# A change to a kernel

A Trainium2 kernel in Tile. Each change is traced through the code before it is run; then its result is given, and at the end why.

## The inputs

From the reference program:

~~~python
D_MODEL = 1024
BATCH = 1
SEQ = 1024
DEPTH = 1
PLE_DIM = 256
NORM_EPS = 1e-6
S5_WIDTH = 512
S5_GROUP = 16
S5_GROUPS = S5_WIDTH // S5_GROUP
S5_STATE = 64
S5_DT_MIN = 1e-3
S5_DT_MAX = 1e-1
LRU_WIDTH = 1280
LRU_HEADS = 10
LRU_HEAD_DIM = LRU_WIDTH // LRU_HEADS
LRU_C = 8.0
CONV_WIDTH = 4
IN_SPLITS = (
    S5_WIDTH,
    2 * S5_WIDTH,
    2 * S5_WIDTH + LRU_WIDTH,
    2 * S5_WIDTH + 2 * LRU_WIDTH,
    2 * S5_WIDTH + 2 * LRU_WIDTH + D_MODEL,
)
IN_COLS = 2 * S5_WIDTH + 2 * LRU_WIDTH + 2 * D_MODEL
kernel_name = 'hybrid_s5_rglru_gated_parallel'
~~~

The reference program's inputs, by name, type and shape:

~~~text
x: float32 [1, 1024, 1024]
p: float32 [1, 1, 1024, 256]
g_pre: float32 [1, 1024]
w_in: float32 [1, 1024, 5632]
s5_a_re: float32 [1, 32, 64]
s5_a_im: float32 [1, 32, 64]
s5_log_dt: float32 [1, 32]
s5_b_re: float32 [1, 32, 64, 16]
s5_b_im: float32 [1, 32, 64, 16]
s5_c_re: float32 [1, 32, 16, 64]
s5_c_im: float32 [1, 32, 16, 64]
s5_d: float32 [1, 512]
w_glu: float32 [1, 512, 1024]
w_bs: float32 [1, 512, 1024]
conv_w: float32 [1, 4, 1280]
conv_b: float32 [1, 1280]
lru_w_a: float32 [1, 10, 128, 128]
lru_b_a: float32 [1, 1280]
lru_w_x: float32 [1, 10, 128, 128]
lru_b_x: float32 [1, 1280]
lru_lambda: float32 [1, 1280]
w_bl: float32 [1, 1280, 1024]
w_out: float32 [1, 1024, 1024]
g_post: float32 [1, 1024]
w_ple: float32 [1, 256, 1024]
w_ple_gate: float32 [1, 1024, 1024]
~~~

## The kernel

This version passes the check below. Parts that the changes do not touch are left out, as marked.

~~~python
import math
from contextlib import ExitStack
import concourse.bass as bass
import concourse.tile as tile
from concourse import mybir
from concourse._compat import with_exitstack
from concourse.masks import make_identity
F32 = mybir.dt.float32
F32R = mybir.dt.float32r
I32 = mybir.dt.int32
AF = mybir.ActivationFunctionType
ALU = mybir.AluOpType
PSUM = bass.MemoryType.PSUM
DRAM = bass.MemoryType.DRAM
P = 128
NT = 1024
HT = 512
ND = 8
NS = 4
NL = 10
# ... lines 21 to 29 left out
def weight_plan():
    blocks, quads = [], []
    def chunk(names):
        first = len(blocks)
        blocks.extend(names)
        return (first, len(names))
    def cut(c):
        for o in range(0, c[1], 4):
            quads.append(("plain", c, o, min(4, c[1] - o)))
    def col(name, m, ks):
        return [(name, k, m) for k in ks]
    def plain(names):
        for o in range(0, len(names), 8):
            cut(chunk(names[o:o + 8]))
    for m in range(0, ND, 2):
        plain(col("w_ple", m, range(2)) + col("w_ple", m + 1, range(2)))
    lo, hi = range(4), range(4, ND)
    plain(col("w_in", 0, lo) + col("w_in", 1, lo))
    plain(col("w_in", 2, lo) + col("w_in", 0, hi))
    plain(col("w_in", 1, hi) + col("w_in", 2, hi))
    plain(col("w_in", 3, range(ND)))
    for m in (*range(36, 44), *range(28, 36), 4, 5):
        plain(col("w_in", m, range(ND)))
    def gated(m, head):
        c = chunk(col("w_in", m, range(ND)))
        quads.append(("plain", c, 0, 4))
        if head >= 0:
            plain([("w_a", head, 0), ("w_x", head, 0)])
        quads.append(("plain", c, 4, 4))
    for m in range(NL):
        gated(8 + m, m - 1)
# ... lines 61 to 76 stand in the diff
        cut(chunk(col("w_out", m, ks) + col("w_out", m + 2, ks)))
    for m, ks in ((0, lo), (4, lo), (0, hi)):
        outs(m, ks)
    for m in range(0, ND, 2):
        c0, c1 = (chunk(col("w_out", m + i, range(ND))) for i in range(2))
        quads.extend((part, c0, c1, 4) for part in ("O2", "S3", "S1", "O4" if m else "S4"))
    for m, ks in ((1, hi), (5, hi), (4, hi)):
        outs(m, ks)
    cs = [chunk(col("w_ple_gate", m, range(ND))) for m in range(ND)]
    for h in range(2):
        if not h:
            for ks in (lo, hi):
                cut(chunk(col("w_ple_gate", 0, ks) + col("w_ple_gate", 1, ks)))
        for c in cs[0 if h else 2:]:
            cut(c)
    return blocks, quads
BLOCKS, QUADS = weight_plan()
FIRST = ("O2",)
def chunk_users():
    last, begun = {}, {}
    for i, q in enumerate(QUADS):
        for c in q[1:2] if q[0] == "plain" else q[1:3]:
            if q[0] in FIRST or q[0] == "plain" and q[2] == 0:
# ... lines 100 to 103 left out
class Weights:
# ... lines 105 to 107 left out
    def __init__(self, ctx, tc, src):
        self.nc = tc.nc
        self.src = src
        self.rawp = ctx.enter_context(tc.tile_pool(name="wraw", bufs=self.RAW))
        self.tmp = ctx.enter_context(tc.tile_pool(name="wtmp", bufs=1))
        self.ring = ctx.enter_context(tc.tile_pool(name="wring", bufs=self.RING))
# ... lines 114 to 122 left out
    def load(self, c):
        if c[1] == 2:
            t = self.tmp.tile([P, 2 * P], F32, tag="rawg", name=f"wraw{self.loads}")
# ... lines 126 to 128 left out
        self.nc.sync.dma_start(t[:, :c[1] * P], self.src[:, c[0] * P:(c[0] + c[1]) * P])
        return t
    def fetch(self, upto):
        while self.fetched <= min(upto, len(QUADS) - 1):
            q = QUADS[self.fetched]
            need = 2 if q[0] in FIRST else 1 if q[0] == "plain" and q[2] == 0 else 0
# ... lines 135 to 138 left out
            for c in q[1:1 + need]:
                live.append(LAST[self.fetched, c])
                self.raws[c] = self.load(c)
            self.fetched += 1
    def sum(self, upto):
        G = self.nc.gpsimd
        while len(self.ready) <= min(upto, len(QUADS) - 1):
# ... lines 146 to 149 left out
            if q[0] == "O2" and len(self.done) < i:
                return
            def add(name, a, b, op, into=None):
                if into is None:
                    s[name] = self.tmp.tile([P, HT], F32, tag=name, name=f"w{name}_{i}")
# ... lines 155 to 157 left out
            if q[0] == "plain":
                _, c, o, n = q
                self.ready.append((self.raws[c][:, o * P:(o + n) * P], n))
                continue
            if q[0] in FIRST:
                r0, r1 = (self.raws[c] for c in q[1:3])
                s.update(A11=r0[:, :HT], A12=r0[:, HT:], A21=r1[:, :HT], A22=r1[:, HT:])
            if q[0] == "O2":
                self.lows(i)
                add("S1", "A21", "A22", ALU.add)
                add("S2", "S1", "A11", ALU.subtract)
            if q[0] in ("S4", "O4"):
                add("S4", "A12", "S2", ALU.subtract, "S2")
            if q[0] == "S3":
                add("S3", "A11", "A21", ALU.subtract, "A21")
            self.ready.append((s[q[0].replace("O", "S")], 4))
    def make(self, upto):
        nc = self.nc
        while len(self.done) <= min(upto, len(QUADS) - 1):
            i = len(self.done)
            self.sum(i)
            src, n = self.ready[i]
            t = self.ring.tile([P, 2, 4, P], F32R, tag="q", name=f"wq{i}")
            hi = t[:, 0].rearrange("p b m -> p (b m)")[:, :n * P]
            lo = t[:, 1].rearrange("p b m -> p (b m)")[:, :n * P]
            nc.scalar.activation(hi, src, AF.Copy)
            q = QUADS[i]
            if q[0] == "plain" and BLOCKS[q[1][0]][0] in self.BY_DMA:
                nc.scalar.activation(lo, src, AF.Copy, scale=-1.0)
                nc.gpsimd.dma_start(lo.bitcast(F32), src, accum_op=ALU.add)
            else:
                self.owed.append((i, lo, src, hi))
            self.done.append(t)
    def lows(self, upto):
        while self.owed and self.owed[0][0] <= upto:
            _, lo, src, hi = self.owed.pop(0)
            self.nc.vector.tensor_tensor(lo, src, hi.bitcast(F32), ALU.subtract)
    def next(self):
        self.make(self.pos)
        self.lows(self.pos)
        t = self.done[self.pos]
        n = QUADS[self.pos][3]
        self.pos += 1
        return [(t[:, 0, b, :], t[:, 1, b, :]) for b in range(n)]
    def ahead(self, held=1):
        n = self.pos + self.RING - 1 - held
        self.make(n)
        self.lows(n - 1)
        self.fetch(n + 8)
        self.sum(n + 2)
@with_exitstack
def tile_hybrid_trunk(
    ctx: ExitStack,
    tc: tile.TileContext,
    x: bass.AP,
    p: bass.AP,
    w: bass.AP,
    cpar: bass.AP,
    spar: bass.AP,
    out: bass.AP,
):
    nc = tc.nc
    V, S, G, T = nc.vector, nc.scalar, nc.gpsimd, nc.tensor
    const = ctx.enter_context(tc.tile_pool(name="const", bufs=1))
    dram = ctx.enter_context(tc.tile_pool(name="dram", bufs=1, space=DRAM))
    px = ctx.enter_context(tc.tile_pool(name="px", bufs=2, space=PSUM))
    wide_ctx = ExitStack()
    pw2 = wide_ctx.enter_context(tc.tile_pool(name="pw2", bufs=3, space=PSUM))
    W = Weights(ctx, tc, w)
    pages = ctx.enter_context(tc.tile_pool(name="pages", bufs=1))
    page_pool = {i: pages for i in range(14)}
    def page(i, name, dt=F32R):
        return page_pool[i].tile([P, 2 * NT], dt, tag=f"pg{i}", name=name)
    ple_d = dram.tile([ND, P, NT], F32, name="ple_d")
    sgl_d = dram.tile([ND, P, NT], F32, name="sgl_d")
# ... lines 233 to 239 stand in the diff
        t = const.tile(shape, dt, name=name)
        if value is not None:
            V.memset(t, value)
        return t
    ones = cst([P, P], "ones", 1.0)
    ident = cst([P, P], "ident")
    make_identity(nc, ident)
    halfpi = cst([P, 1], "halfpi", math.pi / 2)
    cp_t = cst([P, sum(n for _, n in CPAR)], "cp_t")
    sp8 = cst([P, NL], "sp8")
    nsp8 = cst([P, NL], "nsp8")
    cp = {}
    o = 0
    for nm, n in CPAR:
        cp[nm] = cp_t[:, o:o + n]
        o += n
    gpre, gpost, conv_w, conv_b, b_a, b_x = (
        cp[n] for n in ("g_pre", "g_post", "conv_w", "conv_b", "b_a", "b_x"))
    HALF = [slice(0, HT), slice(HT, NT)]
    def split(hi, lo, src, eng=None):
        S.activation(hi, src, AF.Copy)
        (eng or V).tensor_tensor(lo, src, hi.bitcast(F32), ALU.subtract)
    def three(ps, wb, xb, start, stop, more=False):
        (wh, wl), (xh, xl) = wb, xb
        T.matmul(ps, wh, xh, start=start, stop=False, skip_group_check=more)
        T.matmul(ps, wh, xl, start=False, stop=False, skip_group_check=more)
# ... lines 266 to 272 stand in the diff
        for g in list(bg):
            if next(g, bg) is bg:
                bg.remove(g)
    def drain():
        while bg:
            tick()
    def plain(nk, rhs, name, halves=(0, 1), wblocks=None):
        ps = {h: bank(f"ps_{name}_{h}") for h in halves}
        k = 0
        while k < nk:
            if wblocks is None:
                W.ahead()
            for wb in (wblocks or W.next()):
                for h in halves:
                    three(ps[h], wb, rhs(k, h), k == 0, k == nk - 1)
                k += 1
            if wblocks is None:
                tick()
        return ps
    def two(nk, rhs, name, pre=lambda k: None, ps=None):
        if ps is None:
            ps = [[bank(f"ps_{name}{t}_{h}") for h in range(2)] for t in range(2)]
        for k0 in range(0, nk, 4):
            wb = W.next()
            if k0 + 4 <= nk:
                wb += W.next()
            n = len(wb) // 2
            for k in range(k0, k0 + n):
                pre(k)
                if k % 2 == 0:
                    W.ahead(2)
                for t in range(2):
                    for h in range(2):
                        three(ps[t][h], wb[t * n + k - k0], rhs(k, h), k == 0, k == nk - 1)
                tick()
        return ps
    def rows(rhs, name, nk=ND, between=lambda q: False):
        ps = wide(f"ps_{name}")
        k, held = 0, 1
        while k < nk:
            W.ahead(held)
            for wb in W.next():
                for h in range(2):
                    three(ps[:, HALF[h]], wb, rhs(k, h), k == 0, k == nk - 1)
                k += 1
                if k % 2 == 0:
                    tick()
            held = 1 + bool(between(k // 4 - 1))
        return ps
    def tok_rstd(v, ssqs, n, name, res, diag):
        nch = n // P
        ps = px.tile([P, HT], F32, tag="px", name=f"pst_{name}")
        for c in range(nch):
            for j, ssq in enumerate(ssqs):
# ... lines 327 to 330 left out
        V.tensor_scalar(var, ps[:, :nch], 1.0 / (ND * P), EPS, ALU.mult, ALU.add)
        S.activation(sd, var, AF.Sqrt)
# ... lines 333 to 341 left out
        for h in range(n // HT):
            pb = px.tile([P, HT], F32, tag="px", name=f"psb_{name}_{h}")
            for c in range(4):
                T.matmul(pb[:, c * P:(c + 1) * P], ones, diag[:, 4 * h + c, :], start=True, stop=True)
            res.append(pb)
        yield
    def pexp(take, src, n):
        x0, kf, q, e, m1 = (take(n) for _ in range(5))
        si = take(n).bitcast(I32)
        V.tensor_scalar(x0, src, -87.3, 89.0, ALU.max, ALU.min)
# ... lines 352 to 354 left out
        V.tensor_scalar(kf, kf, MAGIC, None, ALU.subtract)
# ... lines 356 to 370 left out
        V.tensor_scalar(q, sc, 0.5, None, ALU.subtract)
# ... lines 372 to 378 left out
    def weave(*gens):
        gens = list(gens)
        while gens:
            for g in list(gens):
                if next(g, weave) is weave:
                    gens.remove(g)
            yield
    def quarter(t):
        return t.rearrange("p (k n) -> p k n", n=HT)
    tc.swap_default_side()
    s5x = ExitStack()
    sk = s5x.enter_context(tc.tile_pool(name="sk", bufs=1))
    pctx = ExitStack()
    prob = pctx.enter_context(tc.tile_pool(name="prob", bufs=1))
    pro = pctx.enter_context(tc.tile_pool(name="pro", bufs=1))
    x_half = [pool.tile([P, 4, NT], F32, name=f"xt{i}") for i, pool in enumerate((pro, prob))]
    def xt(k, s=slice(0, NT)):
        return x_half[k // 4][:, k % 4, s]
    def two_rows(i, name, dt=F32):
        return page(i, name, dt).rearrange("p (k n) -> p k n", k=2)
# ... lines 399 to 403 left out
    scratch = page(8, "scratch", F32)
# ... lines 405 to 407 left out
    braw = page(7, "braw", F32)
    ET = mybir.EngineType
    ctx.enter_context(tc.manual_schedule(engines={ET.PE, ET.DVE, ET.Activation, ET.Pool}))
# ... lines 411 to 422 left out
    warm = px.tile([P, HT], F32, tag="px", name="warm")
    for _ in range(10):
        T.matmul(warm[:, :P], ones, ones, start=True, stop=True)
    def load_x(ks):
        for k in ks:
            nc.sync.dma_start(xt(k), x[k * P:(k + 1) * P, :])
    W.fetch(0)
    for k in range(2):
        for h in range(2):
            nc.sync.dma_start(pf[:, k, HALF[h]], p[k * P:(k + 1) * P, HALF[h]])
    load_x(range(0, 3))
    W.fetch(1)
    load_x(range(3, 6))
    W.fetch(2)
    load_x(range(6, 8))
    nc.sync.dma_start(cp_t, cpar)
    W.fetch(3)
    nc.sync.dma_start(pt, spar[:, :NPT])
    W.fetch(4)
    def weights(upto):
        W.make(upto)
        W.lows(upto)
    S.activation(nsp8[:, 0:1], halfpi, AF.Sqrt)
    weights(0)
    for k in range(2):
        for h in range(2):
            split(p_hi[:, k, HALF[h]], p_lo[:, k, HALF[h]], pf[:, k, HALF[h]])
# ... lines 450 to 453 left out
    def s5_params():
        used = [NPT]
        def take(n):
            used[0] += n
            assert used[0] <= 2 * NT
# ... lines 459 to 513 left out
        V.tensor_scalar(kq, kq, MAGIC, None, ALU.subtract)
# ... lines 515 to 517 left out
        S.activation(sn, ph, AF.Sin, scale=0.5)
        S.activation(cs, ph, AF.Sin, scale=-0.5, bias=halfpi)
# ... lines 520 to 562 left out
        def wide(t, sign):
            if sign:
                s_ = take(32)
                G.tensor_tensor(s_, t, sgn.to_broadcast([P, 32]), ALU.mult)
                t = s_
            return t.unsqueeze(2).to_broadcast([P, 32, 16])
# ... lines 569 to 600 left out
    def hplain(k, h):
        hi, lo = hq[f"B{1 + k // 4}{1 + h}"]
        return hi[:, k % 4, :], lo[:, k % 4, :]
    def h_hi(k):
        for h in range(2):
            xs = xt(k, HALF[h])
            V.scalar_tensor_tensor(xs, xs, gpre[:, k:k + 1], rb[h], ALU.mult, ALU.mult)
            S.activation(hplain(k, h)[0], xs, AF.Copy)
    def h_lo(k):
        for h in range(2):
            hi, lo = hplain(k, h)
# ... lines 612 to 616 left out
    def evict(m):
        sb = ple_sb[m // 2][:, m % 2]
        S.activation(sb, rows_ps[m], AF.Copy)
# ... lines 620 to 629 left out
    for m in range(ND):
        if m % 2 == 0:
            wb = W.next()
        ps = wide(f"ps_ple{m}")
        rows_ps.append(ps)
        for k in range(2):
            for h in range(2):
                three(ps[:, HALF[h]], wb[2 * (m % 2) + k], (p_hi[:, k, HALF[h]], p_lo[:, k, HALF[h]]), k == 0, k == 1)
            if k == 0 and m == 7:
                next(stats)
        if m == 5:
            next(stats)
            next(stats)
# ... lines 643 to 648 left out
        W.fetch(9)
    h_pages((("B11", 0), ("B12", 10)))
# ... lines 651 to 656 left out
    S.activation(d_skip, pt[:16, NPT - 32:], AF.Copy)
    def u_half(m, h, ps, up):
        up = up.rearrange("p (j k) -> p j k", j=8)
        S.activation(up.rearrange("p j k -> p k j"), ps.rearrange("p (k j) -> p k j", j=8), AF.Copy)
        nc.sync.dma_start(u_d[m].rearrange("g c j k -> (g c) j k")[:, :, 64 * h:64 * h + 64], up)
    ups = quarter(page(9, "ups", F32))
    us = [wide(f"ps_u{t}") for t in range(3)]
    wbs = [W.next() for _ in range(3)]
    def u_col(t, k, wb):
        for h in range(2):
            three(us[t][:, HALF[h]], wb[k % 4], hplain(k, h), k == 0, k == ND - 1)
    for k in range(4):
        if k == 2:
            h_pages((("B21", 4), ("B22", 12)))
        if k:
            h_hi(k + 1)
            h_lo(k)
            W.make(6 + k)
            W.lows(5 + k)
# ... lines 676 to 680 left out
    W.lows(9)
    h_lo(7)
    bg.append(prep_all(7))
    for t in range(3):
        wb = W.next()
        for k in range(4, ND):
            u_col(t, k, wb)
            if k % 2:
                W.ahead()
                tick()
        for h in range(2):
            up = ups[:, 2 * t + h, :] if t < 2 else pro.tile([P, HT], F32, tag=f"up{h}", name=f"up{h}")
            u_half(t, h, us[t][:, HALF[h]], up)
    pctx.close()
    ev = s5x.enter_context(tc.tile_pool(name="ev", bufs=2))
    wk = s5x.enter_context(tc.tile_pool(name="wk", bufs=1))
# ... lines 697 to 702 left out
    def s5_table(hb):
        i0 = 2 * hb
        tt = wk.tile([P, 2, 2, P], F32, tag="tt", name=f"tt{hb}", bufs=2)
# ... lines 706 to 709 left out
        for m in range(7):
# ... lines 711 to 713 left out
            src = tt[:, :, :, 0:n]
            dst = tt[:, :, :, n:2 * n]
            V.tensor_tensor(dst, src, er, ALU.mult)
            V.tensor_tensor(sb[:, :, :, :n], src, ei, ALU.mult)
            V.tensor_tensor(dst[:, 0], dst[:, 0], sb[:, 1, :, :n], ALU.subtract)
# ... lines 719 to 723 left out
    def s5_out_weights(hb):
        if hb == 0:
            G.tensor_tensor(cc[:, 0], cc[:, 0], sgn.to_broadcast([P, 512]), ALU.mult)
        ca = wk.tile([P, 4, 9, 16], F32, tag="ca", name=f"ca{hb}", bufs=2)
# ... lines 728 to 730 left out
        c1, c2 = (t[:, 4 * hb:4 * hb + 4, :].unsqueeze(2).to_broadcast([P, 4, 9, 16]) for t in (c_1, c_2))
        G.tensor_tensor(ca, pr, c1, ALU.mult)
        G.tensor_tensor(t9, pi, c2, ALU.mult)
        G.tensor_tensor(ca, ca, t9, ALU.subtract)
    def s5_main(hb, table, before):
        b, i0, g0 = hb // 2, 2 * hb, 4 * (hb % 2)
# ... lines 737 to 746 left out
        V.tensor_tensor(wt, wt, wu, ALU.subtract)
# ... lines 748 to 758 left out
        nc.sync.dma_start(U, u_d[b][g0:g0 + 4].rearrange("g c j k -> (c j) g k"))
        ps = px.tile([P, HT], F32, tag="px", name=f"pwin{hb}")
# ... lines 761 to 763 left out
        S.activation(win.rearrange("p g n -> p (g n)"), ps, AF.Copy)
        yield
        kt = wk.tile([P, 576], F32, tag="kt", name=f"kt{hb}")[:16, :HT].rearrange("p (g m) -> p g m", g=4)
        ps = px.tile([P, HT], F32, tag="px", name=f"pkt{hb}")
# ... lines 768 to 770 left out
        S.activation(kt.rearrange("p g m -> p (g m)"), ps[:16, :], AF.Copy)
# ... lines 772 to 778 left out
        next(table, None)
        yield
        pq = wk.tile([P, 4, P], F32, tag="win", name=f"pq{hb}").rearrange("p (r i) n -> p r i n", r=2)
        for g2 in range(2):
            for r in range(2):
                S.activation(pq[64 * g2:64 * g2 + 64, r], pin[64 * r:64 * r + 64, :, g2, :], AF.Copy)
# ... lines 785 to 790 left out
        V.tensor_tensor(q[:, 1], ta[:, 1], tb[:, 0], ALU.subtract)
# ... lines 792 to 797 left out
        next(table, None)
# ... lines 799 to 803 left out
        for g2 in range(2):
            s = slice(64 * g2, 64 * g2 + 64)
            V.tensor_tensor(q[:64, :, g2, 1:], ta[s, 0, :, :e], tb[s, 1, :, :e], ALU.subtract)
            V.tensor_tensor(q[64:, :, g2, 1:], ta[s, 1, :, :e], tb[s, 0, :, :e], ALU.add)
        next(table, None)
        yield
        def finish():
# ... lines 811 to 813 left out
            ps = px.tile([P, HT], F32, tag="px", name=f"py{hb}")
# ... lines 815 to 819 left out
            S.activation(ysb.rearrange("p g k -> p (g k)"), ps, AF.Gelu_apprx_tanh)
            nc.sync.dma_start(y_d[b][:, :, g0:g0 + 4].rearrange("j c g k -> (j c) g k"), ysb)
# ... lines 822 to 829 left out
        before = lambda: None
# ... lines 831 to 834 left out
    def light(wm, dst, silu, tile, **kw):
        ps = rows(hplain, f"L{wm}", **kw)
        t = tile(f"sg_{wm}")
        S.activation(t, ps, AF.Sigmoid)
        if silu:
            V.tensor_tensor(t, t, ps, ALU.mult)
        nc.sync.dma_start(dst, t)
    def ev_tile(name):
        return ev.tile([P, NT], F32, tag="c", name=name)
    u3 = rows(hplain, "u3")
    def u_last():
        up = ev_tile("up3")
        for h in range(2):
            u_half(3, h, u3[:, HALF[h]], up[:, HALF[h]])
        yield
    bg.append(u_last())
    bg.append(s5_all())
    for m in range(ND):
        light(36 + m, sgl_d[m], False, ev_tile)
    for m in range(ND):
        light(28 + m, sgs_d[m], False, ev_tile)
    for m in range(2):
        light(4 + m, sil_d[m], True, ev_tile)
    drain()
# ... lines 859 to 870 stand in the diff
        g = l1.tile([P, NT], F32, tag="g", name=f"g{m}", bufs=2)
        r, i, ta, sq = (l1.tile([P, NT], F32, tag=n, name=f"{n}{m}") for n in ("r", "i", "ta", "sq"))
        chl = l1.tile([P, 2, NT], F32R, tag="chl", name=f"chl{m}")
        def conv(ps):
            S.activation(c, ps, AF.Identity, scale=w_[3], bias=conv_b[:, m:m + 1])
            for d in (1, 2, 3):
                V.scalar_tensor_tensor(c[:, d:], ps[:, :NT - d], w_[3 - d], c[:, d:], ALU.mult, ALU.add)
        def early():
            yield
            for h in range(2):
                split(chl[:, 0, HALF[h]], chl[:, 1, HALF[h]], c[:, HALF[h]])
        def gate(ps):
            S.activation(sq, ps, AF.Sigmoid)
            V.tensor_tensor(g, sq, ps, ALU.mult)
        held = []
        def gates(h):
            if h == 0:
                held.extend(W.next())
            for t, b, bias in ((r, held[0], b_a), (i, held[1], b_x)):
                ps = px.tile([P, HT], F32, tag="px", name=f"pg{m}{h}")
                three(ps, b, (chl[:, 0, HALF[h]], chl[:, 1, HALF[h]]), True, True)
                S.activation(t[:, HALF[h]], ps, AF.Sigmoid, bias=bias[:, m:m + 1])
            if h == 1:
                bg.append(late())
            return h == 0
        def late():
            S.activation(ta, r, AF.Tanh, scale=sp8[:, m:m + 1])
            V.tensor_tensor(i, i, c, ALU.mult)
            S.activation(r, r, AF.Exp, scale=nsp8[:, m:m + 1])
            S.activation(sq, r, AF.Square)
            yield
            V.scalar_tensor_tensor(ta, sq, 1.0, ta, ALU.add, ALU.mult)
            S.activation(ta, ta, AF.Sqrt)
            yield
# ... lines 905 to 920 stand in the diff
        conv, early, gate, gates = lru_head(m)
        conv(rows(hplain, f"rx{m}", between=between))
        bg.append(early())
        gate(rows(hplain, f"rg{m}"))
        between = gates
# ... lines 926 to 948 stand in the diff
    geo = []
    def gel_build():
        for _ in range(5):
            yield
        for b in range(NS):
            t = page(12 + b, f"geo{b}").rearrange("p (s n) -> p s n", s=2)
            geo.append(t)
            S.activation(t[:, 0], gel[b // 2][:, b % 2], AF.Copy)
# ... lines 957 to 1013 stand in the diff
    mgt = []
    def mgrow(d):
        return mgt[d // 2][:, d % 2]
    def mg(q, k):
# ... lines 1018 to 1024 stand in the diff
        else:
            S.activation(hi, src, AF.Copy)
        late.append((eng or V, lo, src, hi))
        flush(1)
    def flush(n=0):
        while len(late) > n:
            eng, lo, src, hi = late.pop(0)
            eng.tensor_tensor(lo, src, hi.bitcast(F32), ALU.subtract)
    def op_split(name, k, src, copy=False):
# ... lines 1034 to 1049 stand in the diff
        yield
        yield
        k = d % 4
        if d < 4:
            op_split("B11", k, mg(11, k))
            flush()
            return
        op_split("B21", k, mg(21, k))
        q11, q12, q22, t = mg(11, k), mg(12, k), mg(22, k), tmp[:, k % 2, :]
        V.tensor_tensor(q11, q12, q11, ALU.subtract)
        V.tensor_tensor(t, q22, q11, ALU.subtract)
        op_split("T2", k, t)
        yield
        V.tensor_tensor(q12, q22, q12, ALU.subtract)
        op_split("T3", k, q12)
        V.tensor_tensor(mg(21, k), mg(21, k), t, ALU.subtract)
        flush()
    def ysr_(k, h):
        return ys[k][:, 0, HALF[h]], ys[k][:, 1, HALF[h]]
    for _ in range(3):
# ... lines 1070 to 1081 stand in the diff
    def t1_ops():
        op("T1", 16)
        for k in range(4):
            if k == 3:
                yield
                yield
            op_split("T1", k, mg(11, k), k % 2 == 1)
            if k:
                flush()
                yield
    def b22_ops():
        op("B22", 7)
        for k in range(4):
            op_split("B22", k, mg(22, k), k % 2 == 1)
            if k % 2:
                flush()
                yield
    def last_op():
        op("T4", 12)
        for k in range(4):
            op_split("T4", k, mg(21, k))
            if k % 2:
# ... lines 1104 to 1110 stand in the diff
    sq, ssq = ([t[:, HALF[i]] for i in range(2)] for t in (
        h2.tile([P, NT], F32, tag=f"g{j}", name=n) for j, n in enumerate(("sq", "ssq"))))
# ... lines 1113 to 1119 stand in the diff
        counts[h] += 1
        if n == 0:
            S.activation(ssq[h], src, AF.Square)
        else:
            add_square(h)
            S.activation(sq[n % 2], src, AF.Square)
            pending[h].append(sq[n % 2])
    def add_square(h):
        for t in pending[h]:
            V.tensor_tensor(ssq[h], ssq[h], t, ALU.add)
        pending[h].clear()
    def product(ps, name, start):
        W.ahead()
        hi, lo = mop[name]
        for k, wb in enumerate(W.next()):
            three(ps, wb, (hi[:, k, :], lo[:, k, :]), start and k == 0, k == 3, not start)
        tick()
    bg.append(t1_ops())
    xs = [bank(f"oX{p}") for p in range(4)]
    for p_ in range(4):
        product(xs[p_], "B11", True)
        S.activation(mixt(2 * p_, 1), xs[p_], AF.Copy)
        if p_ > 1:
            S.activation(mixt(2 * p_, 0), xs[p_], AF.Copy)
    bg.append(b22_ops())
    for p_ in range(2):
        product(xs[p_], "B21", False)
        S.activation(mixt(2 * p_, 0), xs[p_], AF.Copy)
        square(0, xs[p_])
    add_square(0)
    for p_ in range(4):
        u, c21, c22 = mixt(2 * p_, 1), mixt(2 * p_ + 1, 0), mixt(2 * p_ + 1, 1)
        ps = bank(f"oY{p_}")
        product(ps, "T2", True)
        V.tensor_tensor(u, u, ps, ALU.add)
        if p_ == 3:
            bg.append(last_op())
        ps = bank(f"oZ{p_}")
        product(ps, "T3", True)
        V.tensor_tensor(c21, u, ps, ALU.add)
        ps = bank(f"oW{p_}")
        product(ps, "T1", True)
# ... lines 1162 to 1164 left out
        ps = bank(f"oV{p_}")
        product(ps, "B22", True)
        V.tensor_tensor(u, u, ps, ALU.add)
        square(1, u)
    drain()
    x1hl = {}
    squares = [[], []]
    def post_half(h):
        out_ = []
        while squares[h]:
# ... lines 1175 to 1177 left out
        st = tok_rstd(dg[:, 2, 32 * h:32 * h + 32], [ssq[h]], HT, f"post{h}", out_, dg[:, h, :])
        if h == 0:
            yield
        next(st)
        next(st)
# ... lines 1183 to 1186 left out
        x1hl[h] = hl = quads8(mpg[h], f"x1hl{h}")
        for k in range(ND):
            mk = mixt(k, h)
            V.tensor_tensor(mk, mk, rb, ALU.mult)
            V.scalar_tensor_tensor(x1(k, h), mk, gpost[:, k:k + 1], x1(k, h), ALU.mult, ALU.add)
            lagged(hl(1, k), x1(k, h), hl(0, k), G if k in (1, 3, 4, 5) else V)
            if k == ND - 1:
                flush()
            yield
    def gate_half(h, hl):
        def rhs(k, _):
            return hl(0, k), hl(1, k)
        first = {}
        if h:
            for n in range(4):
                q, m = n // 2, n % 2
                if not q:
                    first[m] = bank(f"ps_pg{h}{m}")
                W.ahead()
                for b, wb in enumerate(W.next()):
                    three(first[m], wb, rhs(4 * q + b, h), q + b == 0, q * b == 3)
                tick()
        for m in range(ND):
            pl = plp[:, m % 4, :]
            nc.sync.dma_start(pl, ple_d[m][:, HALF[h]])
            sb = sbp[:, m % 4, :]
            def finish(ps, cs):
                S.activation(sb[:, cs], ps, AF.Sigmoid)
                V.tensor_tensor(sb[:, cs], sb[:, cs], pl[:, cs], ALU.mult)
                V.tensor_tensor(sb[:, cs], sb[:, cs], x1(m, h)[:, cs], ALU.add)
                nc.sync.dma_start(out[m * P:(m + 1) * P, h * HT + cs.start:h * HT + cs.stop], sb[:, cs])
            if h or m < ND - 1:
                finish(first.get(m) or plain(ND, rhs, f"pg{h}{m}", (h,))[h], slice(0, HT))
                continue
            W.ahead()
            wq = [W.next(), W.next()]
            for c in range(2):
                cs = slice(c * HT // 2, (c + 1) * HT // 2)
                ps = bank(f"ps_pgz{c}")[:, :HT // 2]
# ... lines 1226 to 1239 stand in the diff
    drain()
    gate_half(0, x1hl[0])
def kernel(**inputs):
    import numpy as np
    import concourse.bacc as bacc
    from concourse.bass_utils import run_bass_kernel_spmd
    a = {n: np.asarray(v) for n, v in inputs.items()}
    def cols(v):
        return v.reshape(-1, P).T
    blocks = []
    for nm, k, m in BLOCKS:
        if nm in ("w_a", "w_x"):
            blocks.append(a["lru_" + nm][0, k])
        else:
            blocks.append(a[nm][0, k * P:(k + 1) * P, m * P:(m + 1) * P])
    def states(v):
        return np.concatenate([np.tile(v.T, (2, 1)), v.reshape(16, P).T], axis=1)
    def stacked(re, im):
        def rows(t):
            return t.transpose(1, 0, 2).reshape(64, 512)
        return np.concatenate([np.concatenate([rows(t) for t in (re, im)]),
                               np.concatenate([rows(t) for t in (im, re)])], axis=1)
    v = {
# ... lines 1263 to 1268 left out
        "conv_w": a["conv_w"][0].reshape(4, NL, P).transpose(2, 1, 0).reshape(P, NL * 4),
# ... lines 1270 to 1285 left out
    aps = [
        nc.dram_tensor(n, t.shape, mybir.dt.from_np(t.dtype), kind="ExternalInput").ap()
        for n, t in arrays.items()
    ]
    aps.append(nc.dram_tensor("out_t", (NT, NT), F32, kind="ExternalOutput").ap())
# ... lines 1291 to 1294 left out
~~~

## The check

Each version is built for the chip and then run in the instruction-level simulator with its race detector on. The run must end, and the outputs must be finite and agree with the reference within bounds. A version can fail by a data race, a semaphore race, a deadlock, NaN or inf, wrong values, a read of memory that it has not written, or a refusal by the build. The simulator fills memory that was never written with NaN and refuses most reads of bytes that still belong to an earlier tile. Tile gives a tile its slot at its first write; tiles of one tag take their slots in the order in which the code first writes them, while other ready work may be reordered; a deadlock over slots is found when the kernel is built. The race detector takes semaphore waits and drains, with what follows from them, as order. Queue order serves between TensorE's matmuls and transposes, except in the row-tile case below; on another engine it does not order a compute instruction's write after an earlier compute instruction's read, whatever the distance. It also counts as data races, when nothing orders them, two engines on one PSUM bank and 32-partition quadrant, reads included; two matmuls from different row tiles of one tiling mode into one bank and quadrant; and two Pool instructions in which different Q7 cores both read or both write the same 16 partitions, the cores being counted from each operand's start partition. A wait on an engine's compute instruction covers its earlier compute instructions. Most reads of SBUF or PSUM bytes last written under another tensor's name are refused, padding included.

## Change 1, to the kernel above

~~~diff
--- before.py
+++ after.py
@@ -61,16 +61,20 @@
         plain(col("w_in", 18 + m, range(ND)))
     gated(6, NL - 1)
     plain(col("w_in", 7, range(ND)))
-    for d in range(ND):
-        if d == 3:
-            for j in range(NS):
-                plain(col("w_glu", 4 + j, range(NS)) + col("w_glu", j, range(NS)))
-        if d == 0:
-            for ks in (range(0, 4), range(4, 8), range(8, 10)):
-                plain(col("w_bl", 0, ks) + col("w_bl", 1, ks))
-        elif d > 1:
-            for ks in (range(0, 8), range(8, 10)):
-                plain(col("w_bl", d, ks))
+    hi2 = range(8, NL)
+    for ks in (lo, hi):
+        for m in (0, 4):
+            plain(col("w_bl", m, ks) + col("w_bl", m + 2, ks))
+    plain([b for m in range(0, ND, 2) for b in col("w_bl", m, hi2)])
+    for j in range(NS):
+        plain(col("w_glu", 4 + j, range(NS)) + col("w_glu", j, range(NS)))
+    for m in range(0, ND, 2):
+        c0, c1 = (chunk(col("w_bl", m + i, range(8))) for i in range(2))
+        for part in ("O2", "S1", "P", "S3", "S4", "A22"):
+            if part == "P":
+                plain(col("w_bl", m, hi2) + col("w_bl", m + 1, hi2))
+            else:
+                quads.append((part, c0, c1, 4))
     for n in range(0, ND, 2):
         plain([b for d in F_ROWS[n:n + 2] for b in col("w_bs", d, range(NS))])
     def outs(m, ks):
@@ -233,7 +237,6 @@
     sgs_d = dram.tile([ND, P, NT], F32, name="sgs_d")
     sil_d = dram.tile([NS, P, NT], F32, name="sil_d")
     ms_d = dram.tile([ND, P, NT], F32, name="ms_d")
-    yl_d = dram.tile([P, NT], F32, name="yl_d")
     u_d = dram.tile([NS, 8, 16, 8, P], F32, name="u_d")
     y_d = dram.tile([NS, 8, 16, 8, P], F32, name="y_d")
     def cst(shape, name, value=None, dt=F32):
@@ -266,7 +269,9 @@
         T.matmul(ps, wl, xh, start=False, stop=stop, skip_group_check=more)
     def bank(name):
         return pp.tile([P, HT], F32, tag="pp", name=name)
+    wides = [0]
     def wide(name):
+        wides[0] += 1
         return pw2.tile([P, NT], F32, tag="pw2", name=name)
     bg = []
     def tick():
@@ -859,12 +864,21 @@
     s5x.close()
     lctx = ExitStack()
     l1 = lctx.enter_context(tc.tile_pool(name="l1", bufs=1))
-    yl_home = {m: i for m, i in enumerate((2, 3, 6, 7, 8, 9, 4, 5, 10, 11))}
     yl, yl_raw = {}, {}
-    def yl_page(m):
-        t = page(yl_home[m], f"yl{m}", F32).rearrange("p (s n) -> p s n", s=2)
-        yl[m] = t.bitcast(F32R)
-        return t
+    yr = []
+    def yrow(k):
+        if k % 2 == 0:
+            yr.append(page(6 + k // 2, f"yr{k // 2}", F32).rearrange("p (k n) -> p k n", k=2))
+        return yr[k // 2][:, k % 2]
+    bops = {}
+    def bop(name, i, j):
+        bops[name] = [quarter(page(n, f"b{name}{n}")) for n in (i, j)]
+    bop("B11", 2, 3)
+    def bq(q, k):
+        return yr[(k + 4 * (q // 20)) // 2][:, k % 2, HALF[q % 10 - 1]]
+    def bsplit(name, k, src):
+        hi, lo = bops[name]
+        split(hi[:, k, :], lo[:, k, :], src)
     def lru_head(m):
         w_ = [conv_w[:, 4 * m + j:4 * m + j + 1] for j in range(4)]
         c = l1.tile([P, NT], F32, tag="c", name=f"c{m}", bufs=2)
@@ -905,16 +919,16 @@
             V.tensor_tensor(i, i, ta, ALU.mult)
             V.tensor_tensor_scan(sq, r, i, 0.0, ALU.mult, ALU.add)
             yield
-            t = l1.tile([P, NT], F32, tag=f"yr{m}", name=f"yr{m}") if m in (6, 7) else g
+            t = yrow(m) if m < 8 else l1.tile([P, NT], F32, tag=f"yr{m}", name=f"yr{m}")
             V.tensor_tensor(t, sq, g, ALU.mult)
             yl_raw[m] = t
-            if m == NL - 1:
-                nc.sync.dma_start(yl_d, t)
-            if m < 6:
-                yl_page(m)
-                S.activation(yl[m][:, 0], t, AF.Copy)
+            yield
+            if m < 4:
+                bsplit("B11", m, bq(11, m))
                 yield
-                V.tensor_tensor(yl[m][:, 1], t, yl[m][:, 0].bitcast(F32), ALU.subtract)
+                V.tensor_tensor(bq(11, m), bq(12, m), bq(11, m), ALU.subtract)
+            elif m < 8:
+                V.tensor_tensor(bq(12, m - 4), bq(22, m - 4), bq(12, m - 4), ALU.subtract)
         return conv, early, gate, gates
     between = lambda q: False
     for m in range(NL):
@@ -926,23 +940,26 @@
     gel = []
     def gel_load():
         for i in range(2):
-            gel.append(page(i, f"gel{i}", F32).rearrange("p (b n) -> p b n", b=2))
+            gel.append(page(10 + i, f"gel{i}", F32).rearrange("p (b n) -> p b n", b=2))
         for b in range(NS):
             v = gel[b // 2][:, b % 2].rearrange("p (j k) -> p j k", j=8)
             for g in range(8):
                 nc.sync.dma_start(v[16 * g:16 * g + 16], y_d[b][:, :, g].rearrange("j c k -> c j k"))
+    while wides[0] % 3 != 1:
+        wide("skip")
     light(6, sil_d[2], True, lambda name: l1.tile([P, NT], F32, tag="c", name=name, bufs=2), between=between)
     light(7, sil_d[3], True, lambda name: l1.tile([P, 2, NT], F32R, tag="chl", name=name).bitcast(F32)[:, 0])
     drain()
     gel_load()
-    for m in range(6, NL):
-        t = yl_page(m)
-        if m % 2:
-            V.tensor_copy(yl[m][:, 0], yl_raw[m])
-        else:
-            S.activation(yl[m][:, 0], yl_raw[m], AF.Copy)
-        V.tensor_tensor(yl[m][:, 1], yl_raw[m], t[:, 0], ALU.subtract)
+    bop("B21", 0, 1)
+    for k in range(4):
+        bsplit("B21", k, bq(21, k))
+    for m in (8, 9):
+        yl[m] = page(m - 4, f"yl{m}").rearrange("p (s n) -> p s n", s=2)
+        split(yl[m][:, 0], yl[m][:, 1], yl_raw[m])
     lctx.close()
+    wide_ctx.close()
+    pp = ctx.enter_context(tc.tile_pool(name="pp", bufs=6, space=PSUM))
     rp = ctx.enter_context(tc.tile_pool(name="rp", bufs=1))
     page_pool.update({i: rp for i in (14, 15, 16, 17, 18)})
     h2 = ctx.enter_context(tc.tile_pool(name="h2", bufs=1))
@@ -957,57 +974,139 @@
             yield
             V.tensor_tensor(t[:, 1], gel[b // 2][:, b % 2], t[:, 0].bitcast(F32), ALU.subtract)
             yield
-    def ylr(k, h):
-        return yl[k][:, 0, HALF[h]], yl[k][:, 1, HALF[h]]
-    def bl(ds):
-        gs = {}
-        for d in ds:
-            gs[d] = h2.tile([P, NT], F32, tag=f"g{d % 2}", name=f"blg{d}")
-            nc.sync.dma_start(gs[d], sgl_d[d])
-        if len(ds) > 1:
-            ps = [wide(f"ps_bl{d}") for d in ds]
-            two(NL, ylr, "bl", ps=[[t[:, HALF[h]] for h in range(2)] for t in ps])
-        else:
-            ps = [rows(ylr, f"bl{ds[0]}", nk=NL)]
-        for t, d in zip(ps, ds):
-            V.tensor_tensor(gs[d], gs[d], t, ALU.mult)
-            nc.sync.dma_start(ms_d[d], gs[d])
+    def bprod(ps, name, start):
+        W.ahead()
+        hi, lo = bops[name]
+        for k, wb in enumerate(W.next()):
+            three(ps, wb, (hi[:, k, :], lo[:, k, :]), start and k == 0, k == 3, not start)
+        tick()
+    def btail(ps, wb, h, start):
+        for k, w_ in zip((8, 9), wb):
+            three(ps, w_, (yl[k][:, 0, HALF[h]], yl[k][:, 1, HALF[h]]), start and k == 8, k == 9, not start)
+    def brow(d, h, gt, ps):
+        V.tensor_tensor(gt, gt, ps, ALU.mult)
+        nc.sync.dma_start(ms_d[d][:, HALF[h]], gt)
     bg.append(gel_build())
-    bl((0, 1))
-    bl((2,))
+    bu = quarter(page(18, "bu", F32))
+    xs = [bank(f"bX{p}") for p in range(4)]
+    gts = []
+    for p_ in range(4):
+        bprod(xs[p_], "B11", True)
+        S.activation(bu[:, p_, :], xs[p_], AF.Copy)
+        if p_ < 2:
+            gts.append(h2.tile([P, NT], F32, tag=f"g{p_}", name=f"bg{p_}"))
+            for i in range(2):
+                nc.sync.dma_start(gts[p_][:, HALF[i]], sgl_d[4 * p_ + 2 * i][:, HALF[0]])
+    for p_ in range(4):
+        bprod(xs[p_], "B21", False)
+    for q in range(2):
+        W.ahead()
+        wb = W.next()
+        for i in range(2):
+            btail(xs[2 * q + i], wb[2 * i:2 * i + 2], 0, False)
+            brow(4 * q + 2 * i, 0, gts[q][:, HALF[i]], xs[2 * q + i])
+        tick()
     drain()
-    ysf = [page(i, f"ysf{i}", F32).rearrange("p (k n) -> p k n", k=2) for i in range(2)]
+    bop("T2", 16, 17)
+    bop("T1", 2, 3)
+    def t_ops():
+        for k in range(4):
+            t = btmp[:, k % 2, :]
+            V.tensor_tensor(t, bq(22, k), bq(11, k), ALU.subtract)
+            bsplit("T2", k, t)
+            yield
+            V.tensor_tensor(bq(21, k), bq(21, k), t, ALU.subtract)
+            yield
+        for k in range(4):
+            bsplit("T1", k, bq(11, k))
+            yield
+    ysf = [page(10 + i, f"ysf{i}", F32).rearrange("p (k n) -> p k n", k=2) for i in range(2)]
     def ysr(j):
         return ysf[j // 2][:, j % 2]
     for j in range(NS):
         nc.sync.dma_start(ysr(j), sil_d[j])
-    et = page(11, "et", F32).rearrange("p (i n) -> p i n", i=2)
+    et = page(0, "et", F32).rearrange("p (i n) -> p i n", i=2)
+    btmp = quarter(page(1, "btmp", F32))
+    bg.append(t_ops())
     def ger(k, h):
         return geo[k][:, 0, HALF[h]], geo[k][:, 1, HALF[h]]
-    def by_slot(t):
-        return t.rearrange("p (k j) -> p j k", j=8)
-    ys = []
+    def brows(rhs, name, nk):
+        ps = [bank(f"ps_{name}{h}") for h in range(2)]
+        for k in range(nk):
+            if k % 4 == 0:
+                W.ahead()
+                wb = W.next()
+            for h in range(2):
+                three(ps[h], wb[k % 4], rhs(k, h), k == 0, k == nk - 1)
+            if k % 2:
+                tick()
+        return ps
+    def by_slot(t, h):
+        return t.rearrange("p (k j) -> p j k", j=8)[:, 4 * h:4 * h + 4]
+    def slots(ps):
+        return ps.rearrange("p (j k) -> p j k", j=4)
     for j in range(NS):
         t, y = et[:, j % 2], ysr(j)
-        pb = rows(ger, f"eb{j}", nk=NS)
-        S.activation(by_slot(t), pb.rearrange("p (j k) -> p j k", j=8), AF.Sigmoid)
+        for h, ps in enumerate(brows(ger, f"eb{j}", NS)):
+            S.activation(by_slot(t, h), slots(ps), AF.Sigmoid)
         V.tensor_tensor(t, t, y, ALU.mult)
-        pa = rows(ger, f"ea{j}", nk=NS)
-        V.tensor_tensor(by_slot(y), by_slot(t), pa.rearrange("p (j k) -> p j k", j=8), ALU.mult)
-        ys.append(page((16, 17, 18, 0)[j], f"ys{j}").rearrange("p (s n) -> p s n", s=2))
-        S.activation(ys[j][:, 0], y, AF.Copy)
-        V.tensor_tensor(ys[j][:, 1], y, ys[j][:, 0].bitcast(F32), ALU.subtract)
-    def yl_last():
-        t = yl_page(NL - 1)
-        nc.sync.dma_start(t[:, 1], yl_d)
-        yield
-        V.tensor_copy(yl[NL - 1][:, 0], t[:, 1])
-        V.tensor_tensor(yl[NL - 1][:, 1], t[:, 1], t[:, 0], ALU.subtract)
-    bg.append(yl_last())
-    for d in range(3, ND):
-        bl((d,))
+        for h, ps in enumerate(brows(ger, f"ea{j}", NS)):
+            V.tensor_tensor(by_slot(y, h), by_slot(t, h), slots(ps), ALU.mult)
     drain()
-    mpg = ((7, 8, 12, 13), (14, 15, 16, 17))
+    ys = []
+    def late_ops():
+        for name, i, j, q in (("T3", 12, 13, 12), ("B22", 14, 15, 22), ("T4", 0, 1, 21)):
+            bop(name, i, j)
+            for k in range(4):
+                bsplit(name, k, bq(q, k))
+            yield
+        yield
+        for j in range(NS):
+            ys.append(page(PG[(16, 17, 18, 0)[j]], f"ys{j}").rearrange("p (s n) -> p s n", s=2))
+            for h in range(2):
+                split(ys[j][:, 0, HALF[h]], ys[j][:, 1, HALF[h]], ysr(j)[:, HALF[h]])
+                yield
+    PG = (9, 18, 5, 2, 3, 16, 17, 10, 11, 12, 13, 4, 14, 15, 0, 1, 6, 7, 8)
+    late_bl = late_ops()
+    next(late_bl)
+    bg.append(late_bl)
+    for p_ in range(4):
+        m, u = 2 * p_, bu[:, p_, :]
+        ga = h2.tile([P, NT], F32, tag="g0", name=f"ga{p_}")
+        gb = h2.tile([P, NT], F32, tag="g1", name=f"gb{p_}")
+        nc.sync.dma_start(ga, sgl_d[m + 1])
+        nc.sync.dma_start(gb[:, :HT], sgl_d[m][:, HALF[1]])
+        z, w_, v = (bank(f"b{n}{p_}") for n in "ZWV")
+        bprod(z, "T2", True)
+        V.tensor_tensor(z, z, u, ALU.add)
+        S.activation(u, z, AF.Copy)
+        bprod(w_, "T1", True)
+        S.activation(gb[:, HT:], w_, AF.Copy)
+        V.tensor_tensor(w_, w_, u, ALU.add)
+        W.ahead()
+        wb = W.next()
+        btail(v, wb[2:], 1, True)
+        W.ahead(2)
+        hi, lo = bops["T3"]
+        for k, b in enumerate(W.next()):
+            three(z, b, (hi[:, k, :], lo[:, k, :]), False, k == 3, True)
+        tick()
+        S.activation(u, z, AF.Copy)
+        V.tensor_tensor(v, v, gb[:, HT:], ALU.add)
+        V.tensor_tensor(v, v, u, ALU.add)
+        brow(m + 1, 1, ga[:, HALF[1]], v)
+        btail(w_, wb[:2], 1, False)
+        W.ahead(2)
+        hi, lo = bops["B22"]
+        for k, b in enumerate(W.next()):
+            three(w_, b, (hi[:, k, :], lo[:, k, :]), False, k == 3, True)
+        tick()
+        brow(m, 1, gb[:, :HT], w_)
+        btail(z, wb[2:], 0, False)
+        bprod(z, "T4", False)
+        brow(m + 1, 0, ga[:, HALF[0]], z)
+    drain()
+    mpg = ((10, 11, 14, 15), (0, 1, 6, 7))
     def quads8(idx, name):
         t = [[quarter(page(idx[2 * s + q], f"{name}{s}{q}")) for q in range(2)] for s in range(2)]
         return lambda s, k: t[s][k // 4][:, k % 4, :]
@@ -1018,7 +1117,7 @@
         return mgrow(k + 4 * (q // 20))[:, HALF[q % 10 - 1]]
     mop = {}
     def op(name, i):
-        mop[name] = [quarter(page(i + s, f"m{name}{s}")) for s in range(2)]
+        mop[name] = [quarter(page(PG[i + s], f"m{name}{s}")) for s in range(2)]
     def lagged(lo, src, hi, eng=None, copy=False):
         if copy:
             V.tensor_copy(hi, src)
@@ -1034,16 +1133,16 @@
         lagged(mop[name][1][:, k, :], src, mop[name][0][:, k, :], V, copy)
     op("B11", 7)
     op("B21", 9)
-    mgt = [page(3 + i, f"mg{i}", F32).rearrange("p (k n) -> p k n", k=2) for i in range(4)]
+    mgt = [page(PG[3 + i], f"mg{i}", F32).rearrange("p (k n) -> p k n", k=2) for i in range(4)]
     op("T2", 12)
     op("T3", 14)
-    tmp = quarter(page(1, "mtmp", F32))
-    gsp = page(11, "gsp", F32).rearrange("p (k n) -> p k n", k=2)
+    tmp = quarter(page(PG[1], "mtmp", F32))
+    gsp = page(PG[11], "gsp", F32).rearrange("p (k n) -> p k n", k=2)
     late, gls = [], []
     def sgs_load():
         n = len(gls)
         if n < ND:
-            g = gsp[:, n // 2 % 2] if n % 2 else h2.tile([P, NT], F32, tag=f"g{n // 2 % 2}", name=f"gs{n}")
+            g = h2.tile([P, NT], F32, tag=f"g{n // 2 % 2}", name=f"gs{n}") if n % 2 else gsp[:, n // 2 % 2]
             nc.sync.dma_start(g, sgs_d[F_ROWS[n]])
             gls.append(g)
     def merged(d):
@@ -1070,12 +1169,10 @@
         sgs_load()
     for n, d in enumerate(F_ROWS):
         sgs_load()
-        ps = rows(ysr_, f"F{d}", nk=NS)
-        V.tensor_tensor(mgrow(d), gls[n], ps, ALU.mult)
+        for h, ps in enumerate(brows(ysr_, f"F{d}", NS)):
+            V.tensor_tensor(mgrow(d)[:, HALF[h]], gls[n][:, HALF[h]], ps, ALU.mult)
         G.dma_start(mgrow(d), ms_d[d], accum_op=ALU.add)
         bg.append(merged(d))
-    wide_ctx.close()
-    pp = ctx.enter_context(tc.tile_pool(name="pp", bufs=6, space=PSUM))
     x1p = []
     def x1(k, h):
         return x1p[k // 2][:, k % 2, HALF[h]]
@@ -1104,7 +1201,7 @@
                 yield
         flush()
         for i in (3, 4, 5, 6):
-            x1p.append(page(i, f"x1{i}", F32).rearrange("p (k n) -> p k n", k=2))
+            x1p.append(page(PG[i], f"x1{i}", F32).rearrange("p (k n) -> p k n", k=2))
         for k in range(ND):
             nc.sync.dma_start(x1p[k // 2][:, k % 2], x[k * P:(k + 1) * P, :])
     mix = {1: [None] * 2, 0: [None] * 2}
@@ -1113,7 +1210,7 @@
     counts, pending = [0, 0], [[], []]
     def mixt(row, h):
         if mix[h][row // 4] is None:
-            mix[h][row // 4] = quarter(page(((0, 2), (18, 11))[h][row // 4], f"mix{h}{row // 4}", F32))
+            mix[h][row // 4] = quarter(page(PG[((0, 2), (18, 11))[h][row // 4]], f"mix{h}{row // 4}", F32))
         return mix[h][row // 4][:, row % 4, :]
     def square(h, src):
         n = counts[h]
@@ -1226,14 +1323,14 @@
                 for k in range(ND):
                     three(ps, wq[k // 4][k % 4], [v[:, cs] for v in rhs(k, h)], k == 0, k == ND - 1)
                 finish(ps, cs)
-    dg = quarter(page(1, "diags", F32))
+    dg = quarter(page(PG[1], "diags", F32))
     bg.append(post_half(1))
     for name, row in (("T4", 1), ("T4", 3), ("T4", 5), ("T4", 7), ("B21", 4), ("B21", 6)):
         c, ps = mixt(row, 0), bank(f"oV{row}")
         product(ps, name, True)
         V.tensor_tensor(c, c, ps, ALU.add)
         squares[0].append(c)
-    plp, sbp = (quarter(page(i, n, F32)) for i, n in ((9, "plp"), (10, "sbp")))
+    plp, sbp = (quarter(page(PG[i], n, F32)) for i, n in ((9, "plp"), (10, "sbp")))
     drain()
     bg.append(post_half(0))
     gate_half(1, x1hl[1])
~~~

### Trace

1. Hunks in order.
- Plan: `w_bl` becomes Strassen-Winograd quads (O2, S1, P, S3, S4, A22).
- `yl_d` removed; `wides` counter added.
- `yr` rows on pg6-9, `bops`, B11 on pg2/3; `late` writes them.
- `gel` to pg10/11; `wide("skip")`; B21 on pg0/1; `yl[8]`, `yl[9]` on pg4/5; `pw2` closed, `pp` (6 banks) opened earlier.
- New `bprod`, `btail`, `t_ops`, `brows`, `late_ops`, a Z/W/V loop in PSUM; `mpg`, `PG` remap.
- `sgs_load` parity swap; F loop on `brows`; later pages through `PG`.

2. Quad order against use. Plan: (0,2,lo), (4,6,lo) give four quads, columns 0,2,4,6, for `bprod(xs[p_], "B11")`; the hi quads serve B21. The tail chunk has 8 blocks, two quads: q=0 holds columns 0,2, matching `brow(4*q+2*i)`. GLU: 4+j then j, matching eb, ea. Per pair: T2←O2 (S2), T1←S1, P, T3←S3, B22←S4, T4←A22. `s["A22"]` is set by `s.update`. The orders agree.

3. Are the in-place weight sums safe? O2 reads A21 for S1 before S3 overwrites it. S4 overwrites S2 ("into S2"). With pos at O2 index i, `ahead()` gives n=i+RING-2 and `sum(n+2)` reaches S4 (i+4) possibly before S2's lo is traced. `RING` is left out. `sum(n+2)` reaches S4 only once n+2 ≥ i+4, and `lows(n-1)` covers i once n-1 ≥ i, which holds (n ≥ i+2). The lo of O2 is therefore emitted first. S3 at i+3 overwrites A21, read only by GpSimd's S1. A22's lo of the previous pair is flushed by `self.lows(i)`.

4. Operand algebra. After `late`: bq11 = B12−B11 = T1; bq12 = B22−B12 = T3, with m−4 already processed. `t_ops`: T2 = B22−T1; bq21 = B21−T2 = −T4. P1 = A11·B11 in `bu`. C11 = P1+A12·B21+tail. z = S2·T2+P1 = U2. w = S1·T1+U2 = U4. z += S3·T3 gives U3 (S3 = A11−A21, T3 = B22−B12). v = tail+P5+U3 = C22. w += tail + S4·B22 = C12. z += tail + A22·(B21−T2) = C21. Gates: `ga` row m+1 both halves, `gb[:, :HT]` row m half 1. All match.

5. PSUM written-bits. `z`, `w_`, `v` each start with `start=True` over the full bank, setting all bits. VectorE then adds in place. The Trainium skill, "PSUM — Partial Sum Buffer", states that engine writes leave the bits and a later matmul without `first_mm` adds where the bit is set. Each has its own bank, so accumulation is right. `V.tensor_tensor(z, z, u)` has one PSUM input, fp32 output: legal. `xs` are read by ScalarE between groups, tracked per tile.

6. PSUM slots. px 2 + pp 6 = 8 banks. xs take 4 and are released by `brow`; `brows` take 2; Z/W/V 3 per trip, first written z, w, v in code order, so at most 6 over two trips. `wide("skip")` is never written; the count: 8 ple + 3 u + 1 + 18 + 20 = 50, 50%3 = 2, so two skips. Whether the builder accepts unwritten tiles is not shown; with slots given at first write they take none.

7. Page hand-over in the LRU phase. hq sits on pg0/1?, 10, 4, 12 (`h_pages`, body left out); B11 on 2,3 and yr on 6-9 were also the old `yl_home` pages used there, so no clash with h. After `drain()`: gel on 10/11, B21 on 0/1, yl on 4/5; h has no readers left.

8. geo on 12-15, reading gel, traced by `gel_build` by the end of `drain()`. `ysf` replaces gel on 10/11; `et` pg0 and `btmp` pg1 replace B21, finished. T1 on 2/3 replaces B11. T2 on 16/17. `t_ops` has 12 yields; the GLU gives 16 ticks, then a drain. `late_ops`: T3 on 12/13 immediately; B22 on 14/15 at the first tick (after T2 product of p_=0), T4 on 0/1 at the second (after T1 product). Both exist before use. `et` and `btmp` are done.

9. ys tiles inside the Z/W/V loop. PG[16]=6, PG[17]=7, PG[18]=8, PG[0]=9: the yr pages. Their last readers are the T4 splits (bq21, yr[2], yr[3]) at tick 2, B22 at tick 1, T3 and T1 earlier. Tick 3 hits the bare `yield`; ys[0] starts at tick 4. All yr reads precede. Ticks per trip: T2, T1, T3, B22, T4 = 5; 20 ticks cover 3+8. No slot cycle.

10. Tags g0/g1, bufs 1. `ga{p}` waits for `ga{p-1}`, whose last read is the `ms_d` store issued earlier on the sync queue. Weight loads traced between use the same queue; do they get blocked? `ga{p}` load waits only on trip p−1 work, whose weights were fetched earlier. The store in `brow` waits on V, which waits on matmuls traced before it. All waits point backward in trace order. `gb[:, HT:]` is written by ScalarE before V reads it. `ms_d`: rows 0,2,4,6 half 0 first; per trip (m+1,1), (m,1), (m+1,0). All 16 halves written.

11. Final phase pages. Operands: B11 PG7,8 = 10,11 (ysf, split already); B21 12,13; mgt 2,3,16,17; T2 14,15; T3 0,1; tmp 18; gsp 4; ys 6-9. All distinct. Later: T1 op 16 → 6,7 after F; B22 op 7 → 10,11 replaces mB11, traced after the B11 products; T4 op 12 → 14,15 replaces T2: same index relations as before, since PG is a permutation (9,18,5,2,3,16,17,10,11,12,13,4,14,15,0,1,6,7,8: nineteen distinct). `mpg` old (7,8,12,13),(14,15,16,17) maps to (10,11,14,15),(0,1,6,7): exact. mix: 9, 5, 8, 4; ys[3] on 9, ys[2] on 8 end with F.

12. `sgs_load` swap. Three loads ahead plus one per trip. n: 0 gsp0, 1 g0, 2 gsp1, 3 g1, 4 gsp0, 5 g0. Trip 0 loads n=3; trip 1 loads n=4 into gsp0, whose reader gls[0] was traced in trip 0; trip 2 loads n=5 on g0 after gls[1] read in trip 1. Each buffer is reused four loads later, after its read. `sq`/`ssq` take g0/g1 after F.

13. SBUF: l1 tags yr6/yr7 become yr8/yr9, same size. Raw tag `rawg` and 4-block chunks: P is a 4-block chunk loaded through lines 126-128, which are left out; such chunks already exist for `w_ple`. The raw-slot accounting (`live`, `LAST`) is also left out; A22 extends c1's life to the last quad, and `LAST` covers `q[1:3]` for non-plain quads. `BY_DMA` applies only to plain quads.

14. Weighing. No certain fault is found in printed lines. The riskiest new access is the accumulate onto VectorE-written PSUM in `three(z, b, ..., False, k == 3, True)`, closed by `bprod(z, "T2", True)` having set the bits of that bank. Residual risks: raw-slot deadlock in unseen fetch lines, unwritten `skip` tiles, Strassen rounding. The forecast is a pass.

Verdict before the run: it passes the check (chance of passing: 66 in 100).

### Result

The version passed the check. It also gave the right result on a Trainium2 chip.

## Why change 1 passed

A near version read memory that it had not written, or went out of bounds:

~~~text
RuntimeError: Attempt to read data for sbuf tensor bT40_5248 (id: 491) accessed memory that's potentially conflicting with
  - et_4839 (line 234, id: 461)
~~~

From that version to this one:

~~~diff
--- before.py
+++ after.py
@@ -1060,6 +1060,5 @@
             for k in range(4):
                 bsplit(name, k, bq(q, k))
-                if k % 2:
-                    yield
+            yield
         yield
         for j in range(NS):
~~~

The two versions differ only in `late_ops`. It builds T3, B22 and T4 in the background while the first Z/W/V trip already consumes them. It advances only on `next(late_bl)` and on `tick()`. Four ticks precede the matmuls of `bprod(z, "T4", False)` in trip 0, one each after the T2, T1, T3 and B22 products. The tick inside that `bprod` comes after its matmuls.

With one `yield` per operand, all four `bsplit` calls run together: T3 at `next`, B22 at tick 1, T4 at tick 2. Every quarter is written before it is read.

In the near version `if k % 2: yield` halves each advance. T3 finishes at tick 1 and B22 at tick 3, both in time. T4 gets k = 0, 1 at tick 4, and k = 2, 3 only at tick 5, after its matmuls are traced. The message fits: `bT40` is T4's hi tile on page 0, and its unwritten quarters still belong to `et = page(0, "et", F32)`. The message does not name the reader; it is likely the k = 2 matmul.

The rule, seen in the message, is the simulator's: most reads of bytes still held by an earlier tile are refused, this one included. `last_op` also has `if k % 2:`, but a `drain()` stands before its T4 products. The near version on a chip: not run.

The trace in hindsight. The forecast was right. Step 8 decided it: B22 at the first tick, T4 at the second, both before use. Step 9 added five ticks per trip and `ys[0]` at tick 4. Step 14 ranked the accumulation onto VectorE-written PSUM as riskiest; the near version broke at the `late_ops` tick count instead. Step 3 (`RING`), step 7 (body of `h_pages`) and step 13 (`live`, `LAST`, `load`) rested on left-out lines, and step 6 left the builder's handling of the two unwritten `skip` tiles open. The pass settles the raw-slot deadlock, the `skip` tiles and the Strassen rounding for these inputs. The chip run supports step 5.

To carry over. When an operand is built by a background generator that advances on `tick()`, count the ticks traced before the first matmul that reads it. Check that every quarter's write falls within them, since the tick at the end of a product comes after its own reads.
